# A change to a kernel

A Trainium2 kernel in Tile for eight cores. Each change is traced through the code before it is run; then its result is given, and at the end why.

## The inputs

From the reference program:

~~~python
D_MODEL = 1024
BATCH = 1
SEQ = 512
DEPTH = 1
HGRN_HEADS = 4
HGRN_HEAD_DIM = 128
HGRN_WIDTH = HGRN_HEADS * HGRN_HEAD_DIM
HGRN_CHUNK = 64
FOX_HEADS = 8
FOX_HEAD_DIM = 64
FOX_WIDTH = FOX_HEADS * FOX_HEAD_DIM
FOX_QBLOCK = 128
PEER_HEADS = 8
PEER_DK = 256
PEER_DK_HALF = PEER_DK // 2
N_KEYS = 128
N_EXPERTS = N_KEYS * N_KEYS
PEER_TOPK = 16
PEER_CHUNK = 128
RMS_EPS = 1e-6
_IN_SIZES = (HGRN_WIDTH, HGRN_WIDTH, HGRN_WIDTH, HGRN_WIDTH,
             FOX_WIDTH, FOX_WIDTH, FOX_WIDTH, FOX_HEADS,
             D_MODEL, D_MODEL)
IN_WIDTH = sum(_IN_SIZES)
IN_SPLITS = tuple(int(v) for v in np.cumsum(_IN_SIZES)[:-1])
kernel_name = "hgrn2_fox_gated_peer_block"
_drawn_inputs = setup_float32
def setup_float32(seed: int = 0) -> dict:
    key = jax.random.key(0)
    ks = jax.random.split(key, 16)
    f32 = jnp.float32
    nrm = lambda k, shape, s: jax.random.normal(k, shape, f32) * s
    return {
        "x": nrm(ks[0], (BATCH, SEQ, D_MODEL), 1.0),
        "norm_mix_w": 1.0 + nrm(ks[1], (DEPTH, D_MODEL), 0.02),
        "w_in": nrm(ks[2], (DEPTH, D_MODEL, IN_WIDTH), D_MODEL ** -0.5),
        "hgrn_lb_logits": nrm(ks[3], (DEPTH + 1, HGRN_WIDTH), 0.5),
        "hgrn_norm_w": 1.0 + nrm(ks[4], (DEPTH, HGRN_WIDTH), 0.02),
        "fox_f_bias": 2.0 + nrm(ks[5], (DEPTH, FOX_HEADS), 0.5),
        "w_branch_hgrn": nrm(ks[6], (DEPTH, HGRN_WIDTH, D_MODEL), HGRN_WIDTH ** -0.5),
        "w_branch_fox": nrm(ks[7], (DEPTH, FOX_WIDTH, D_MODEL), FOX_WIDTH ** -0.5),
        "w_out": nrm(ks[8], (DEPTH, D_MODEL, D_MODEL), D_MODEL ** -0.5),
        "norm_ffn_w": 1.0 + nrm(ks[9], (DEPTH, D_MODEL), 0.02),
        "peer_w_q": nrm(ks[10], (DEPTH, D_MODEL, PEER_HEADS * PEER_DK), D_MODEL ** -0.5),
        "peer_sub_keys": nrm(ks[11], (DEPTH, PEER_HEADS, 2, N_KEYS, PEER_DK_HALF), PEER_DK_HALF ** -0.5),
        "peer_u": nrm(ks[12], (DEPTH, N_EXPERTS, D_MODEL), D_MODEL ** -0.5),
        "peer_v": nrm(ks[13], (DEPTH, N_EXPERTS, D_MODEL), 0.5),
        "norm_final_w": 1.0 + nrm(ks[14], (D_MODEL,), 0.02),
    }
def setup_float32(seed=0):
    import zlib
    import numpy as np
    out = dict(_drawn_inputs(seed))
    spreads = {}
    factors = {'hgrn_norm_w': 3.012, 'norm_final_w': 2.874}
    for name, (base, spread) in spreads.items():
        noise = np.random.default_rng([zlib.crc32(name.encode()), seed]).standard_normal(out[name].shape)
        drawn = base * np.exp(spread * noise) if base else spread * noise
        out[name] = __import__('jax').numpy.asarray(drawn.astype(out[name].dtype))
    for name, factor in factors.items():
        out[name] = (out[name] * factor).astype(out[name].dtype)
    return out
def setup_inputs():
    return {k: jnp.asarray(v).astype(jnp.bfloat16) for k, v in setup_float32(0).items()}
~~~

## The kernel

This version passes the check below.

~~~python
import concourse.bass as bass
from concourse import mybir
from concourse.kernels.custom_comms.mesh import (
    tile_mesh_allgather_device,
    tile_mesh_alltoall_device,
    tile_mesh_einops_device,
    tile_mesh_reducescatter_device,
)
BF = mybir.dt.bfloat16
F32 = mybir.dt.float32
U32 = mybir.dt.uint32
A = mybir.AluOpType
AF = mybir.ActivationFunctionType
AX = mybir.AxisListType
RG = [list(range(8))]
ALL = ("core_a", "core_b", "hbm")
NQ = 4
def input_shard_spec():
    return {
        "hgrn_lb_logits": (None, ("core_a", "core_b")),
        "hgrn_norm_w": (None, ALL),
        "fox_f_bias": (None, ALL),
        "peer_w_q": (None, None, ALL),
        "peer_sub_keys": (None, ALL, None, None, None),
        "peer_u": (None, ALL, None),
        "peer_v": (None, ALL, None),
    }
def kernel(tc, ins, outs):
    nc = tc.nc
    V, S, G, PE, SP = nc.vector, nc.scalar, nc.gpsimd, nc.tensor, nc.sync
    pid = SP.partition_id()
    x = ins["x"]
    def later(inst, before):
        tc.add_manual_dep(inst.ins, before.ins.name, mybir.DependencyInfo(mybir.DependencyClass.NoSync, mybir.DependencyReason.DATA))
        return inst
    def after_dep(inst, before):
        tc.add_manual_dep(inst.ins, before.ins.name, mybir.DependencyInfo(mybir.DependencyClass.Sync, mybir.DependencyReason.DATA))
    w_in = ins["w_in"]
    with (
        tc.sbuf_pool(name="keep", bufs=1) as keep,
        tc.psum_pool(name="ps", bufs=1) as ps,
    ):
        def bank(dt=F32, tag="mx"):
            n = 512 if dt == F32 else 1024
            return ps.tile([128, n], dt, tag=tag, name=tag, bufs={"mx": 4, "ut": 2, "v": 2}[tag])
        ident = keep.tile([128, 128], BF, name="ident")
        G.memset(ident[:], 1.0)
        G.affine_select(ident[:], ident[:], pattern=[[-1, 128]], compare_op=A.is_equal, fill=0.0, base=0, channel_multiplier=1)
        epst = keep.tile([128, 1], F32, name="epst")
        V.memset(epst[:], 1e-6)
        mhalf = keep.tile([128, 4], F32, name="mhalf")
        V.memset(mhalf[:], -0.5)
        S.preload_act_table_set("silu_and_others")
        man = tc.manual_schedule(engines={V.engine, PE.engine})
        man.__enter__()
        peer_cm = tc.sbuf_pool(name="mixp", bufs=1)
        mp = peer_cm.__enter__()
        xt = [mp.tile([128, 1024], BF, name=f"x{i}", tag=f"x{i}") for i in range(4)]
        wn8 = mp.tile([8, 128], BF, name="wn8")
        for i in range(4):
            SP.dma_start(out=xt[i][:], in_=x[0, 128 * i:128 * i + 128, :])
            if i == 1:
                S.dma_start(out=wn8[:], in_=ins["norm_mix_w"][0].rearrange("(k p) -> k p", k=8))
        wst = mp.tile([128, 8, 712], BF, name="wst")
        wv = mp.tile([128, 8, 192], BF, name="wv")
        def wcols(off, n):
            return w_in[0, :, bass.ds(off, n)].rearrange("(k p) c -> p k c", p=128)
        head = (pid // 2) * 128
        par = (pid % 2) * 64
        SP.dma_start(out=wst[:, :, 200:328], in_=wcols(head + 512, 128))
        SP.dma_start(out=wst[:, :, 328:456], in_=wcols(head, 128))
        SP.dma_start(out=wst[:, :, 0:64], in_=wcols(pid * 64 + 2560, 64))
        SP.dma_start(out=wst[:, :, 64:65], in_=wcols(pid + 3584, 1))
        SP.dma_start(out=wst[:, :, 72:136], in_=wcols(pid * 64 + 2048, 64))
        SP.dma_start(out=wst[:, :, 136:200], in_=wcols(pid * 64 + 1536, 64))
        SP.dma_start(out=wv[:, :, 0:64], in_=wcols(head + 1088 - par, 64))
        SP.dma_start(out=wv[:, :, 64:128], in_=wcols(pid * 64 + 1024, 64))
        SP.dma_start(out=wv[:, :, 128:192], in_=wcols(pid * 64 + 3072, 64))
        SP.dma_start(out=wst[:, :, 456:584], in_=wcols(pid * 128 + 3592, 128))
        SP.dma_start(out=wst[:, :, 584:712], in_=wcols(pid * 128 + 4616, 128))
        lbt = mp.tile([128, 2], BF, name="lbt")
        S.dma_start(out=lbt[:], in_=ins["hgrn_lb_logits"].rearrange("a c -> c a"))
        nwt = mp.tile([128, 1], BF, name="nwt")
        S.dma_start(out=nwt[64:128, :], in_=ins["hgrn_norm_w"].rearrange("a c -> c a"))
        fbt = mp.tile([128, 1], BF, name="fbt")
        S.dma_start(out=fbt[64:65, :], in_=ins["fox_f_bias"][:, :])
        wq = keep.tile([128, 8, 256], BF, name="wq")
        SP.dma_start(out=wq[:], in_=ins["peer_w_q"][0].rearrange("(k p) n -> p k n", p=128))
        keys = keep.tile([128, 2, 128], BF, name="keys")
        SP.dma_start(out=keys[:], in_=ins["peer_sub_keys"][0, 0].rearrange("a n d -> n a d"))
        ut = keep.tile([128, 8, 2048], BF, name="ut")
        us = []
        def load_u(es, behind=None):
            for e in es:
                u = keep.tile([128, 1024], BF, tag="us", name="us", bufs=9)
                d = SP.dma_start(out=u[:], in_=ins["peer_u"][0, 128 * e:128 * e + 128, :])
                if behind is not None:
                    after_dep(d, behind)
                us.append(u)
        load_u(range(4))
        wab = mp.tile([128, 8, 1024], BF, name="wab")
        SP.dma_start(out=wab[0:64], in_=ins["w_branch_fox"][0].rearrange("(s p) n -> p s n", p=64))
        SP.dma_start(out=wab[64:128], in_=ins["w_branch_hgrn"][0].rearrange("(s p) n -> p s n", p=64))
        wout = mp.tile([128, 8, 1024], BF, name="wout")
        SP.dma_start(out=wout[:], in_=ins["w_out"][0].rearrange("(k p) n -> p k n", p=128))
        xown = mp.tile([128, 512], BF, name="xown")
        wfb = mp.tile([128, 512], BF, name="wfb")
        for hh in range(2):
            for q in range(NQ):
                SP.dma_start(out=xown[64 * hh + q:64 * hh + 64:4, :], in_=x[0, bass.ds(pid * 64 + 16 * q, 16), 512 * hh:512 * hh + 512])
            SP.dma_start(out=wfb[64 * hh:64 * hh + 64, :], in_=ins["norm_ffn_w"][0:1, 512 * hh:512 * hh + 512].partition_broadcast(64))
        load_u(range(4, 9))
        ones = mp.tile([128, 512], BF, name="ones")
        V.memset(ones[:], 1.0)
        pwarm = bank(F32, "v")
        def keep_warm(n):
            for _ in range(n):
                PE.matmul(pwarm[:], lhsT=ones[:, 0:128], rhs=ones[:], start=True, stop=True)
        keep_warm(7)
        xT = mp.tile([128, 8, 512], BF, name="xT")
        ssq = mp.tile([128, 4], F32, name="ssq")
        rst = mp.tile([128, 4], F32, name="rst")
        junk = mp.tile([128, 1024], BF, name="junk")
        identf = mp.tile([128, 128], F32, name="identf")
        fmask = mp.tile([128, 128], BF, name="fmask")
        V.memset(fmask[:], 0.0)
        hmask = mp.tile([128, 128], F32, name="hmask")
        V.memset(hmask[:], 0.0)
        for j in range(4):
            V.memset(hmask[32 * j:32 * j + 32, 32 * j:32 * j + 32], 1.0)
        V.tensor_copy(identf[:], ident[:])
        onef = mp.tile([128, 128], F32, name="onef")
        V.memset(onef[:], 1.0)
        pwn = bank(BF, "ut")
        PE.transpose(pwn[:, 0:8], wn8[:], ident[0:8, 0:8])
        wcol = mp.tile([128, 8], BF, name="wcol")
        V.tensor_copy(wcol[:], pwn[:, 0:8])
        pts = []
        for i in range(4):
            S.activation(junk[:], xt[i][:], AF.Square, accum_out=ssq[:, i:i + 1])
            pt = bank(BF)
            for k in range(8):
                PE.transpose(pt[:, 128 * k:128 * k + 128], xt[i][:, 128 * k:128 * k + 128], ident[:])
            keep_warm(1)
            V.tensor_tensor(xT[:, :, 128 * i:128 * i + 128], pt[:].rearrange("p (k t) -> p k t", k=8), wcol[:].unsqueeze(2).to_broadcast([128, 8, 128]), op=A.mult)
        pair = mp.tile([128, 128], F32, name="pair")
        G.tensor_copy(pair[:, 0:64], identf[:, 0:64])
        G.tensor_copy(pair[:, 64:128], identf[:, 64:128])
        G.tensor_copy(pair[64:128, 0:64], identf[64:128, 64:128])
        G.tensor_copy(pair[0:64, 64:128], identf[0:64, 0:64])
        for j in range(4):
            r = slice(32 * j, 32 * j + 32)
            G.affine_select(hmask[r, r], hmask[r, r], pattern=[[1, 32]], compare_op=A.is_ge, fill=0.0, base=0, channel_multiplier=-1)
        G.affine_select(fmask[:], fmask[:], pattern=[[-1, 128]], compare_op=A.is_ge, fill=1e30, base=0, channel_multiplier=1)
        stb = mp.tile([128, 4, 128], BF, name="stb")
        def proj(lo, n, parts=1, tag="mx", behind=None):
            p = bank(F32, tag)
            w = 512 // parts
            for c in range(0, 512, w):
                for k in range(8):
                    mm = PE.matmul(p[0:n, c:c + w], lhsT=wst[:, k, lo:lo + n], rhs=xT[:, k, c:c + w], start=(k == 0), stop=(k == 7))
                    if behind is not None and c + k == 0:
                        later(mm, behind)
            return p
        pf = proj(200, 128, parts=2)
        pq = bank()
        for k in range(4):
            PE.matmul(pq[:], lhsT=wst[:, k, 328:456], rhs=xT[:, k, :], start=(k == 0), stop=False)
        prb = bank(F32, "ut")
        dg = mp.tile([128, 4, 128], F32, name="dg", tag="thf")
        V.tensor_scalar(rst[:], ssq[:], 1.0 / 1024, 1e-6, op0=A.mult, op1=A.add)
        G.tensor_tensor(rst[:], rst[:], mhalf[:], op=A.pow)
        for i in range(4):
            V.tensor_scalar(dg[:, i, :], identf[:], rst[:, i:i + 1], None, op0=A.mult)
            PE.matmul(prb[:, 128 * i:128 * i + 128], lhsT=onef[:], rhs=dg[:, i, :], start=True, stop=True)
        rbc = mp.tile([128, 512], F32, name="rbc")
        S.copy(rbc[:], prb[:])
        for k in range(4, 8):
            PE.matmul(pq[:], lhsT=wst[:, k, 328:456], rhs=xT[:, k, :], start=False, stop=(k == 7))
        lb = mp.tile([128, 4], F32, name="lb")
        V.tensor_tensor(lb[:, 0:1], lbt[:, 0:1], lbt[:, 1:2], op=A.subtract)
        S.activation(lb[:, 1:2], lb[:, 0:1], AF.Tanh, scale=0.5)
        V.tensor_scalar(lb[:, 2:3], lb[:, 1:2], 0.25, 0.75, op0=A.mult, op1=A.add)
        V.tensor_scalar(lb[:, 3:4], lb[:, 1:2], -0.25, 0.25, op0=A.mult, op1=A.add)
        lbA, lbB = lb[:, 2:3], lb[:, 3:4]
        nfb = mp.tile([128, 1], F32, name="nfb")
        V.tensor_scalar(nfb[64:65, :], fbt[64:65, :], -1.0, None, op0=A.mult)
        nlbB = mp.tile([128, 1], F32, name="nlbB")
        V.tensor_scalar(nlbB[:], lbB, -1.0, None, op0=A.mult)
        man.__exit__(None, None, None)
        def perm(ap):
            return ap.rearrange("p (s q t) -> p s q t", s=8, q=4)
        def rs(out, p, lo=0, hi=128, **kw):
            return V.tensor_tensor(out, p[lo:hi, :], rbc[lo:hi, :], op=A.mult)
        thf = mp.tile([128, 512], F32, name="thf", tag="thf")
        rs(thf[:], pf)
        S.activation(thf[:], thf[:], AF.Tanh, scale=0.5)
        sqz = mp.tile([128, 512], F32, name="sqz", tag="sc", bufs=2)
        rs(sqz[:], pq)
        sq = mp.tile([128, 512], BF, name="sq")
        last_silu = S.activation(sq[:], sqz[:], AF.Silu)
        kk = mp.tile([128, 512], BF, name="kk")
        G.tensor_scalar(kk[:], thf[:], nlbB[:], lbB, op0=A.mult, op1=A.add)
        exp_set = later(S.preload_act_table_set("natural_log_exp_and_others"), last_silu)
        lf = mp.tile([128, 512], F32, name="lf", tag="x0")
        i0 = S.activation(lf[:], thf[:], AF.Ln, bias=lbA, scale=lbB)
        later(i0, exp_set)
        L = mp.tile([128, 16, 32], F32, name="L", tag="x1")
        Lscan = V.tensor_tensor_scan(L[:].rearrange("p c t -> p (c t)"), ones[:], lf[:], 0.0, op0=A.mult, op1=A.add)
        Lr = mp.tile([128, 16, 32], F32, name="Lr", tag="x2")
        V.tensor_tensor(Lr[:], L[:], L[:, :, 15:16].to_broadcast([128, 16, 32]), op=A.subtract)
        Lr2 = Lr[:].rearrange("p c t -> p (c t)")
        eq = mp.tile([128, 512], BF, name="eq")
        S.activation(eq[:], Lr2, AF.Exp)
        ek = mp.tile([128, 512], BF, name="ek")
        S.activation(ek[:], Lr2, AF.Exp, scale=-1.0)
        qd = mp.tile([128, 512], BF, name="qd")
        V.tensor_tensor(qd[:], sq[:], eq[:], op=A.mult)
        kd = mp.tile([128, 512], BF, name="kd")
        V.tensor_tensor(kd[:], kk[:], ek[:], op=A.mult)
        Fc = mp.tile([128, 15], F32, name="Fc")
        V.tensor_tensor(Fc[:].unsqueeze(2), L[:, 1:16, 15:16], L[:, 0:15, 15:16], op=A.subtract)
        S.activation(Fc[:], Fc[:], AF.Exp)
        qs = mp.tile([128, 15, 32], BF, name="qs")
        G.tensor_tensor(qs[:], qd[:, 32:512].rearrange("p (c t) -> p c t", c=15), Fc[:].unsqueeze(2).to_broadcast([128, 15, 32]), op=A.mult)
        pk = proj(0, 65)
        zf = mp.tile([128, 2, 512], F32, name="zf")
        z = zf[64:65]
        rs(z[:, 0, :], pk, 64, 65)
        S.activation(z[:, 1, :], z[:, 0, :], AF.Abs, bias=fbt[64:65, :])
        S.activation(z[:, 0, :], z[:, 0, :], AF.Relu, bias=nfb[64:65, :], scale=-1.0)
        fk = mp.tile([64, 512], BF, name="fk")
        rs(fk[:], pk, 0, 64)
        pqg = proj(72, 128)
        fq = mp.tile([64, 512], BF, name="fq")
        later(V.scalar_tensor_tensor(fq[:], pqg[0:64, :], -0.125, rbc[0:64, :], op0=A.mult, op1=A.mult), Lscan)
        gz = mp.tile([128, 512], F32, name="gz")
        V.tensor_tensor(gz[64:128].rearrange("p (s t q) -> p s q t", s=8, q=4), perm(pqg[64:128, :]), perm(rbc[64:128, :]), op=A.mult)
        i1 = S.activation(z[:, 1, :], z[:, 1, :], AF.Exp, scale=-1.0)
        later(i1, exp_set)
        S.activation(z[:, 1, :], z[:, 1, :], AF.Ln, bias=1.0)
        V.tensor_tensor(z[:, 0, :], z[:, 0, :], z[:, 1, :], op=A.add)
        V.tensor_tensor_scan(z[:, 1, :], ones[64:65, :], z[:, 0, :], 0.0, op0=A.mult, op1=A.subtract)
        va = mp.tile([128, 4, 192], BF, name="va")
        vh, vf = va[:, :, 0:128], va[:, :, 128:192]
        for i2 in range(2):
            pv = bank()
            for i in (2 * i2, 2 * i2 + 1):
                o = 192 * (i % 2)
                for k in range(8):
                    PE.matmul(pv[:, o:o + 192], lhsT=xT[:, k, 128 * i:128 * i + 128], rhs=wv[:, k, :], start=(k == 0), stop=(k == 7))
            for i in (2 * i2, 2 * i2 + 1):
                o = 192 * (i % 2)
                S.mul(va[:, i, :], pv[:, o:o + 192], rst[:, i:i + 1])
        ptk = bank(BF)
        for i in range(4):
            PE.transpose(ptk[:, 128 * i:128 * i + 128], kd[:, 128 * i:128 * i + 128], ident[:])
        kdn = mp.tile([128, 512], BF, name="kdn")
        V.tensor_copy(kdn[:], ptk[:, 0:512])
        psc = bank(F32, "ut")
        for i in range(4):
            PE.matmul(psc[:, 128 * i:128 * i + 128], lhsT=kd[:, 128 * i:128 * i + 128], rhs=qd[:, 128 * i:128 * i + 128], start=True, stop=True)
        Q = [None] * 16
        R = [None] * 16
        pkv = [bank() for _ in range(4)]
        for i in range(4):
            for j in range(4):
                r = slice(32 * j, 32 * j + 32)
                kv_end = PE.matmul(pkv[j][:, 128 * i:128 * i + 128], lhsT=kdn[r, 128 * i:128 * i + 128], rhs=vh[r, i, :], start=True, stop=True)
        for i in range(4):
            for j in range(4):
                c = 4 * i + j
                if c == 15:
                    break
                Q[c] = mp.tile([128, 128], F32, tag="Q", name="Q", bufs=4) if c < 14 else mp.tile([128, 128], BF, name="Q14")
                if c == 0:
                    Q0 = V.tensor_copy(Q[c][:], pkv[0][:, 0:128])
                else:
                    V.scalar_tensor_tensor(Q[c][:], Q[c - 1][:], Fc[:, c - 1:c], pkv[j][:, 128 * i:128 * i + 128], op0=A.mult, op1=A.add)
                R[c] = Q[c]
                if c < 14:
                    R[c] = mp.tile([128, 128], BF, tag="R", name="R", bufs=14)
                    (S.copy if c % 2 else G.tensor_copy)(R[c][:], Q[c][:])
        osq = mp.tile([128, 512], BF, name="osq")
        orr = mp.tile([128, 512], F32, name="orr", tag="thf")
        orp = mp.tile([128, 512], F32, name="orp", tag="x0")
        sg = mp.tile([128, 512], F32, name="sg", tag="x2")
        G.tensor_scalar(sg[64:128, :], gz[64:128, :], -80.0, None, op0=A.max)
        S.activation(sg[64:128, :], sg[64:128, :], AF.Exp, scale=-1.0)
        S.activation(sg[64:128, :], sg[64:128, :], AF.Ln, bias=1.0)
        S.activation(sg[64:128, :], sg[64:128, :], AF.Exp, scale=-1.0)
        G.tensor_tensor(sg[64:128, :], gz[64:128, :], sg[64:128, :], op=A.mult)
        ab = mp.tile([128, 8, 64], BF, name="ab")
        ab4 = ab[:].rearrange("p s (t q) -> p s q t", q=4)
        ot = mp.tile([128, 512], F32, name="ot", tag="x1")
        pcb = bank(F32, "v")
        PE.matmul(pcb[:], lhsT=onef[64:65, :], rhs=z[:, 1, :], start=True, stop=True)
        cb = mp.tile([128, 512], F32, name="cb", tag="x3")
        S.copy(cb[:], pcb[:])
        mxs = mp.tile([128, 16], F32, name="mxs")
        PT = mp.tile([128, 4, 4, 128], BF, name="PT")
        scs = [None] * 4
        def fox_scores(i):
            n = 128 * (i + 1)
            pS = bank(F32, "v")
            PE.matmul(pS[:, 0:n], lhsT=fq[:, 128 * i:n], rhs=fk[:, 0:n], start=True, stop=False)
            PE.matmul(pS[:, n - 128:n], lhsT=ident[:], rhs=fmask[:], start=False, stop=True)
            sc = mp.tile([128, 512], F32, tag="sc", name="sc", bufs=2)
            V.tensor_tensor_reduce(sc[:, 0:n], pS[:, 0:n], cb[:, 0:n], 1.0, 3e38, op0=A.add, op1=A.min, accum_out=mxs[:, i:i + 1])
            scs[i] = sc
        def fox_probs(i):
            n = 128 * (i + 1)
            P = mp.tile([128, 512], BF, tag="P", name="P", bufs=4)
            e = S.activation(P[:, 0:n], scs[i][:, 0:n], AF.Exp, scale=-1.0, bias=mxs[:, i:i + 1], accum_out=mxs[:, 4 + i:5 + i])
            dr = mp.tile([128, 128], BF, tag="dr", name="dr", bufs=2)
            V.reciprocal(mxs[:, 8 + i:9 + i], mxs[:, 4 + i:5 + i])
            V.tensor_scalar(dr[:], ident[:], mxs[:, 8 + i:9 + i], None, op0=A.mult)
            ptp = bank(F32, "ut")
            for j in range(i + 1):
                PE.matmul(ptp[:, 128 * j:128 * j + 128], lhsT=P[:, 128 * j:128 * j + 128], rhs=dr[:], start=True, stop=True)
            (V.tensor_copy if i == 3 else S.copy)(PT[:, 0:i + 1, i, :], ptp[:, 0:n].rearrange("p (j t) -> p j t", t=128))
            return e
        gab = mp.tile([128, 8, 2, 64], BF, name="gab")
        def gate(g):
            pg = proj(456 + 128 * g, 128, tag="ut")
            gc = mp.tile([128, 512], F32, name="gc", tag="gc", bufs=2)
            S.copy(gc[:], pg[:])
            return G.tensor_tensor(gab[:, :, g, :].rearrange("p s (t q) -> p s q t", q=4), perm(gc[:]), perm(rbc[:]), op=A.mult)
        fox_scores(0)
        fox_scores(1)
        gate(0)
        fox_scores(2)
        fox_scores(3)
        gates_done = gate(1)
        fox_probs(0)
        fox_probs(1)
        for hh in range(2):
            c = slice(256 * hh, 256 * hh + 256)
            po = bank(F32, ("v", "mx")[hh])
            if hh == 0:
                later(V.tensor_tensor(stb[:], psc[:].rearrange("p (i t) -> p i t", i=4), hmask[:].unsqueeze(1).to_broadcast([128, 4, 128]), op=A.mult), Q0)
            for i in (2 * hh, 2 * hh + 1):
                o = 128 * i - 256 * hh
                PE.matmul(po[:, o:o + 128], lhsT=vh[:, i, :], rhs=stb[:, i, :], start=True, stop=False)
                for j in range(4):
                    n = 4 * i + j
                    if n:
                        PE.matmul(po[:, o + 32 * j:o + 32 * j + 32], lhsT=R[n - 1][:], rhs=qs[:, n - 1, :], start=False, stop=(j == 3))
            S.activation(osq[:, c], po[:, 0:256], AF.Square)
            pss = bank(F32, ("v", "mx")[hh])
            PE.matmul(pss[:, 0:256], lhsT=ones[:, 0:128], rhs=osq[:, c], start=True, stop=True)
            S.activation(orr[64:128, c], pss[64:128, 0:256], AF.Ln, bias=epst[64:128, :], scale=1.0 / 128)
            last_norm = S.activation(orp[64:128, c].rearrange("p (s t q) -> p s q t", s=4, q=4), orr[64:128, c].rearrange("p (s q t) -> p s q t", s=4, q=4), AF.Exp, scale=-0.5)
            V.tensor_tensor(ot[64:128, c].rearrange("p (s t q) -> p s q t", s=4, q=4), po[64:128, 0:256].rearrange("p (s q t) -> p s q t", s=4, q=4), sg[64:128, c].rearrange("p (s t q) -> p s q t", s=4, q=4), op=A.mult)
            ab_last = V.scalar_tensor_tensor(ab[64:128, 4 * hh:4 * hh + 4].rearrange("p s t -> p (s t)"), ot[64:128, c], nwt[64:128, :], orp[64:128, c], op0=A.mult, op1=A.mult)
        fox_probs(2)
        last_exp = fox_probs(3)
        gr = mp.tile([128, 8, 2, 64], BF, name="gr")
        with tc.issue_after(gates_done.ins):
            tile_mesh_alltoall_device(tc, gr[:].rearrange("p s g t -> p s (g t)"), gab[:].rearrange("p s g t -> p s (g t)"), replica_groups=RG)
        pob = bank()
        for j in range(4):
            fox_end = PE.matmul(pob[0:64, 128 * j:512], lhsT=vf[:, j, :], rhs=PT[:, j, j:4, :].rearrange("p i t -> p (i t)"), start=(j == 0), stop=(j == 3))
        ab_done = S.copy(ab4[0:64], perm(pob[0:64, :]))
        wqT = keep.tile([128, 2, 1024], BF, name="wqT")
        keyT = keep.tile([128, 2, 128], BF, name="keyT")
        wsc = keep.tile([128, 8, 256], BF, name="wsc")
        def u_tiles(es, on, behind=None, evict_behind=None):
            for e, eng in zip(es, on):
                pu = bank(BF, ("ut", "v")[e % 2])
                for k in range(8):
                    tr = PE.transpose(pu[:, 128 * k:128 * k + 128], us[e][:, 128 * k:128 * k + 128], ident[:])
                    if k == 0 and behind is not None:
                        later(tr, behind)
                pu3 = pu[:].rearrange("p (k n) -> p k n", k=8)
                ev = (V.tensor_copy if eng == "v" else S.copy)(ut[:, :, 128 * e:128 * e + 128], pu3)
                if eng == "s":
                    later(ev, gr_done)
                if evict_behind is not None and evict_behind.ins.engine == ev.ins.engine:
                    later(ev, evict_behind)
        def key_tiles(behind):
            pkT = bank(BF, "ut")
            for p in range(2):
                tr = PE.transpose(pkT[:, 128 * p:128 * p + 128], keys[:, p, :], ident[:])
                if p == 0:
                    later(tr, behind)
            V.tensor_copy(keyT[:].rearrange("p a n -> p (a n)"), pkT[:, 0:256])
            for p in range(2):
                pt = bank(BF, "ut")
                for k in range(8):
                    PE.transpose(pt[:, 128 * k:128 * k + 128], wq[:, k, 128 * p:128 * p + 128], ident[:])
                V.tensor_copy(wqT[:, p, :], pt[:])
        def score_weights(behind, evict_behind):
            for k2 in range(4):
                pw = bank(F32, "ut")
                for kk2 in range(2):
                    k = 2 * k2 + kk2
                    for p in range(2):
                        mm = PE.matmul(pw[:, 256 * kk2 + 128 * p:256 * kk2 + 128 * p + 128], lhsT=wqT[:, p, 128 * k:128 * k + 128], rhs=keyT[:, p, :], start=True, stop=True)
                        if k2 + kk2 + p == 0:
                            later(mm, behind)
                later(S.copy(wsc[:, 2 * k2:2 * k2 + 2, :].rearrange("p k n -> p (k n)"), pw[:]), evict_behind)
        rab = mp.tile([128, 8, 64], BF, name="rab")
        tile_mesh_alltoall_device(tc, rab[:], ab[:], replica_groups=RG)
        gelu_set = later(later(S.preload_act_table_set("gelu_and_others"), ab_done), last_norm)
        gr_done = later(S.activation(gr[:], gr[:], AF.Tanh, scale=0.5), gelu_set)
        u_tiles(range(0, 4), "vvvs", fox_end, ab_last)
        key_tiles(fox_end)
        m1 = mp.tile([128, 8, 64], BF, name="m1")
        m2 = mp.tile([128, 8, 64], BF, name="m2")
        mg = mg0 = None
        for hh in range(2):
            pa, pb = bank(), bank()
            for k in range(4 * hh, 4 * hh + 4):
                o = 64 * (k % 4)
                for s in range(8):
                    PE.matmul(pa[:, o:o + 64], lhsT=wab[64:128, s, 128 * k:128 * k + 128], rhs=rab[64:128, s, :], start=(s == 0), stop=(s == 7))
                    mg0 = mg if k == 0 and s == 1 else mg0
                    mg = PE.matmul(pb[:, o:o + 64], lhsT=wab[0:64, s, 128 * k:128 * k + 128], rhs=rab[0:64, s, :], start=(s == 0), stop=(s == 7))
            ks = slice(4 * hh, 4 * hh + 4)
            V.scalar_tensor_tensor(m1[:, ks, :], gr[:, ks, 0, :], 1.0, pa[:, 0:256].rearrange("p (k t) -> p k t", k=4), op0=A.add, op1=A.mult)
            V.scalar_tensor_tensor(m2[:, ks, :], gr[:, ks, 1, :], 1.0, pb[:, 0:256].rearrange("p (k t) -> p k t", k=4), op0=A.add, op1=A.mult)
            V.tensor_tensor(m1[:, ks, :], m1[:, ks, :], m2[:, ks, :], op=A.add)
        load_u(range(9, 16), mg0)
        h2 = keep.tile([128, 512], F32, name="h2")
        ph = bank()
        for k in range(8):
            for hh in range(2):
                wo = PE.matmul(ph[64 * hh:64 * hh + 64, :], lhsT=m1[:, k, :], rhs=wout[:, k, 512 * hh:512 * hh + 512], start=(k == 0), stop=(k == 7))
        V.scalar_tensor_tensor(h2[:], ph[:], 0.5, xown[:], op0=A.mult, op1=A.add)
        st2 = keep.tile([128, 4], F32, name="st2")
        h2sq = S.activation(junk[:, 0:512], h2[:], AF.Square, accum_out=st2[:, 0:1])
        u_tiles(range(4, 6), "vs", wo, h2sq)
        pst = bank()
        st_mm = PE.matmul(pst[:, 0:1], lhsT=pair[:], rhs=st2[:, 0:1], start=True, stop=True)
        score_weights(st_mm, h2sq)
        u_tiles(range(6, 8), "vs", st_mm)
        V.tensor_scalar(st2[:, 1:2], pst[:, 0:1], 1.0 / 1024, 1e-6, op0=A.mult, op1=A.add)
        G.tensor_tensor(st2[:, 1:2], st2[:, 1:2], mhalf[:, 0:1], op=A.pow)
        h2d = nc.dram_tensor("h2d", [NQ, 16, 1024], F32)
        h2c = [keep.tile([128, 128], F32, name=f"h2c{q}") for q in range(NQ)]
        xn2 = mp.tile([128, 512], BF, name="xn2")
        V.scalar_tensor_tensor(xn2[:], h2[:], st2[:, 1:2], wfb[:], op0=A.mult, op1=A.mult)
        pt2 = bank(BF)
        for k in range(4):
            xtr = PE.transpose(pt2[:, 128 * k:128 * k + 128], xn2[:, 128 * k:128 * k + 128], ident[:])
        x2s = mp.tile([128, 8, 64], BF, name="x2s")
        V.tensor_copy(x2s[:].rearrange("p (h k) t -> p k h t", h=2), pt2[:, 0:512].rearrange("p (k h t) -> p k h t", k=4, h=2))
        x2 = keep.tile([128, 8, 512], BF, name="x2")
        tile_mesh_allgather_device(tc, x2[:].rearrange("p k (r t) -> p k r t", r=8), x2s[:], "R p k t -> S p k R t", replica_groups=RG)
        u_tiles(range(8, 16), "vsvvsvvs", xtr)
        peer_cm.__exit__(None, None, None)
        with tc.sbuf_pool(name="peer", bufs=1, reuse_waits="tile") as pp:
            iot = pp.tile([128, 128, 16], BF, name="iot")
            G.iota(iot[:], pattern=[[1, 128], [0, 16]], base=0, channel_multiplier=0, allow_small_or_imprecise_dtypes=True)
            iob = pp.tile([128, 16], F32, name="iob")
            G.iota(iob[:], pattern=[[1, 16]], base=0, channel_multiplier=0, allow_small_or_imprecise_dtypes=True)
            s0a = pp.tile([128, NQ, 256], F32, name="s0a")
            for q2 in range(2):
                pss2 = bank()
                for q in (2 * q2, 2 * q2 + 1):
                    for k in range(8):
                        mm = PE.matmul(pss2[:, 256 * (q % 2):256 * (q % 2) + 256], lhsT=x2[:, k, q::4], rhs=wsc[:, k, :], start=(k == 0), stop=(k == 7))
                        first_mm = mm if q + k == 0 else first_mm
                    S.copy(s0a[:, q, :], pss2[:, 256 * (q % 2):256 * (q % 2) + 256])
            vt = pp.tile([128, 16, 1024], BF, name="vt")
            for q in range(NQ):
                for hh in range(2):
                    d = SP.dma_start(out=h2d[q][:, 512 * hh:512 * hh + 512], in_=h2[64 * hh + q:64 * hh + 64:4, :])
                    after_dep(d, first_mm)
            for q in range(NQ):
                S.dma_start(out=h2c[q][:], in_=h2d[q].rearrange("t (b n) -> (t b) n", b=8))
            cidx = [None] * NQ
            def topk(q):
                s0 = s0a[:, q].rearrange("p (a n) -> p a n", a=2)
                s1 = pp.tile([128, 2, 128], F32, tag="s1", name="s1", bufs=1)
                vv = pp.tile([128, 2, 16], F32, tag="vv", name="vv", bufs=2)
                ix = pp.tile([128, 2, 16], U32, tag="ix", name="ix", bufs=2)
                two = range(2)
                for p in two:
                    V.max(vv[:, p, 0:8], s0[:, p, :])
                for p in two:
                    V.match_replace(s1[:, p, :], vv[:, p, 0:8], s0[:, p, :], -3e38)
                for p in two:
                    V.max(vv[:, p, 8:16], s1[:, p, :])
                for p in two:
                    V.max_index(ix[:, p, 0:8], vv[:, p, 0:8], s0[:, p, :])
                ca = pp.tile([128, 16, 16], F32, tag="ca", name="ca", bufs=1)
                V.tensor_tensor(ca[:], vv[:, 0, :].unsqueeze(2).to_broadcast([128, 16, 16]), vv[:, 1:2, :].to_broadcast([128, 16, 16]), op=A.add)
                for p in two:
                    V.max_index(ix[:, p, 8:16], vv[:, p, 8:16], s1[:, p, :])
                ixf = pp.tile([128, 2, 16], BF, tag="ixf", name="ixf", bufs=2)
                ca2 = ca[:].rearrange("p a b -> p (a b)")
                cb2 = pp.tile([128, 256], F32, tag="cb2", name="cb2", bufs=1)
                tv = pp.tile([128, 16], F32, tag="tv", name="tv", bufs=2)
                ti = pp.tile([128, 16], U32, tag="ti", name="ti", bufs=2)
                gt = pp.tile([128, 3, 16], F32, tag="gt", name="gt", bufs=2)
                gs = pp.tile([128, 2], F32, tag="gs", name="gs", bufs=2)
                V.max(tv[:, 0:8], ca2)
                V.tensor_copy(ixf[:], ix[:])
                V.match_replace(cb2[:], tv[:, 0:8], ca2, -3e38)
                V.max_index(ti[:, 0:8], tv[:, 0:8], ca2)
                V.max(tv[:, 8:16], cb2[:])
                jk = pp.tile([128, 2, 16], U32, tag="jk", name="jk", bufs=2)
                V.max_index(ti[:, 8:16], tv[:, 8:16], cb2[:])
                V.tensor_scalar(gt[:, 0, :], tv[:], tv[:, 0:1], None, op0=A.subtract)
                S.activation(gt[:, 0, :], gt[:, 0, :], AF.Tanh, scale=0.5)
                V.tensor_scalar(jk[:, 0, :], ti[:], 4, None, op0=A.logical_shift_right)
                V.tensor_scalar(jk[:, 1, :], ti[:], 15, None, op0=A.bitwise_and)
                eqt = pp.tile([128, 2, 16, 16], BF, tag="eqt", name="eqt", bufs=1)
                co = pp.tile([128, 3, 16], BF, tag="co", name="co", bufs=2)
                V.tensor_tensor(eqt[:], jk[:].unsqueeze(3).to_broadcast([128, 2, 16, 16]), iob[:].unsqueeze(1).unsqueeze(1).to_broadcast([128, 2, 16, 16]), op=A.is_equal)
                V.tensor_scalar(gt[:, 1, :], gt[:, 0, :], -1.0, 1.0, op0=A.mult, op1=A.add)
                V.tensor_tensor(eqt[:], eqt[:], ixf[:].unsqueeze(2).to_broadcast([128, 2, 16, 16]), op=A.mult)
                V.reciprocal(gt[:, 1, :], gt[:, 1, :])
                with nc.allow_low_precision(reason="exact small integers, one nonzero term each"):
                    V.tensor_reduce(co[:, 0:2, :], eqt[:], axis=AX.X, op=A.add)
                V.scalar_tensor_tensor(gt[:, 2, :], gt[:, 0, :], 1.0, gt[:, 1, :], op0=A.add, op1=A.mult)
                V.tensor_reduce(gs[:, 0:1], gt[:, 2, :], axis=AX.X, op=A.add)
                V.reciprocal(gs[:, 1:2], gs[:, 0:1])
                V.tensor_scalar(co[:, 2, :], gt[:, 2, :], gs[:, 1:2], None, op0=A.mult)
                rc = pp.tile([16, 8, 48], BF, tag="rc", name="rc", bufs=2)
                tile_mesh_einops_device(tc, rc[:], co[:].rearrange("p a b -> p (a b)"), rearrange="R (S i) c -> S i R c", replica_groups=RG, stream="idx")
                cidx[q] = rc
            grt = [None] * NQ
            hot = [None] * NQ
            def gates_a(q):
                rc = cidx[q]
                rt = pp.tile([16, 3, 128], BF, tag="rt", name="rt", bufs=2)
                V.tensor_copy(rt[:].rearrange("p v (r k) -> p r v k", r=8), rc[:].rearrange("p r (v k) -> p r v k", v=3))
                pti = bank(BF, "ut")
                for v in range(3):
                    PE.transpose(pti[:, 16 * v:16 * v + 16], rt[:, v, :], ident[0:16, 0:16])
                it = pp.tile([128, 3, 16], BF, tag="it", name="it", bufs=2)
                V.tensor_copy(it[:].rearrange("p v i -> p (v i)"), pti[:, 0:48])
                oq = pp.tile([128, 128, 16], BF, tag="oq", name="oq", bufs=2)
                op_ = pp.tile([128, 128, 16], BF, tag="op", name="op", bufs=2)
                V.tensor_tensor(oq[:], iot[:], it[:, 1:2, :].to_broadcast([128, 128, 16]), op=A.is_equal)
                V.tensor_tensor(op_[:], iot[:], it[:, 0:1, :].to_broadcast([128, 128, 16]), op=A.is_equal)
                V.tensor_tensor(op_[:], op_[:], it[:, 2:3, :].to_broadcast([128, 128, 16]), op=A.mult)
                hot[q] = (oq, op_)
            def gates_b(q):
                oq, op_ = hot[q]
                gsd = pp.tile([128, 8, 16, 16], BF, tag="gsd", name="gsd", bufs=2)
                for t4 in range(4):
                    pg = bank(F32, "ut")
                    for t in range(4):
                        i = 4 * t4 + t
                        PE.matmul(pg[:, 128 * t:128 * t + 128], lhsT=oq[:, :, i], rhs=op_[:, :, i], start=True, stop=True)
                    S.copy(gsd[:, :, :, 4 * t4:4 * t4 + 4].rearrange("p s a t -> p (s a) t"), pg[:].rearrange("p (t e) -> p e t", t=4))
                gq = pp.tile([128, 8, 256], BF, tag="gq", name="gq", bufs=NQ)
                tile_mesh_alltoall_device(tc, gq[:], gsd[:].rearrange("p s a t -> p s (a t)"), replica_groups=RG, stream="g")
                grt[q] = gq
            at = pp.tile([128, 16, 4, 128], BF, name="at", tag="at")
            last_mm = [None]
            def upart(es):
                for e in es:
                    pu = bank()
                    for k in range(8):
                        mm = PE.matmul(pu[:], lhsT=ut[:, k, 128 * e:128 * e + 128], rhs=x2[:, k, :], start=(k == 0), stop=(k == 7))
                    if e < 8:
                        d = SP.dma_start(out=vt[:, 2 * e:2 * e + 2, :], in_=ins["peer_v"][0, 256 * e:256 * e + 256, :].rearrange("(a p) d -> p a d", p=128))
                        after_dep(d, first_mm if e == 0 else last_mm[0])
                    last_mm[0] = mm
                    S.activation(at[:, e].rearrange("p q m -> p m q"), pu[:].rearrange("p (m q) -> p m q", q=4), AF.Gelu)
            wts = [None] * NQ
            def weigh(q, hh):
                if hh == 0:
                    wts[q] = pp.tile([128, 16, 8, 16], BF, tag="wt", name="wt", bufs=2)
                es = slice(8 * hh, 8 * hh + 8)
                V.tensor_tensor(wts[q][:, es], at[:, es, q, :].rearrange("p a (r t) -> p a r t", r=8), grt[q][:].rearrange("p r (a t) -> p a r t", a=16)[:, es], op=A.mult)
            def vhalf(q, ys, hh, mid=None):
                wt = wts[q]
                py = bank(F32, "v")
                for e in range(16):
                    if e == 8 and mid is not None:
                        mid()
                    PE.matmul(py[:], lhsT=wt[:, e].rearrange("p r t -> p (r t)"), rhs=vt[:, e, 512 * hh:512 * hh + 512], start=(e == 0), stop=(e == 15))
                (S.copy if hh == 0 else V.tensor_copy)(ys[:, 512 * hh:512 * hh + 512], py[:])
            def vsend(q, ys):
                yr = pp.tile([128, 128], BF, tag="yr", name="yr", bufs=2)
                tile_mesh_reducescatter_device(tc, yr[:], ys[:], "R (S t) (b n) -> S (t b) n", {"b": 8}, replica_groups=RG)
                return yr
            def finish(q, yr):
                V.tensor_tensor(h2c[q][:], h2c[q][:], yr[:], op=A.add)
                jk2 = pp.tile([128, 128], BF, tag="jk2", name="jk2", bufs=2)
                st3 = pp.tile([128, 3], F32, tag="st3", name="st3", bufs=2)
                S.activation(jk2[:], h2c[q][:], AF.Square, accum_out=st3[:, 0:1])
                prs = bank()
                PE.matmul(prs[:, 0:1], lhsT=blk[:].rearrange("p g j -> p (g j)"), rhs=st3[:, 0:1], start=True, stop=True)
                V.tensor_scalar(st3[:, 1:2], prs[:, 0:1], 1.0 / 1024, 1e-6, op0=A.mult, op1=A.add)
                G.tensor_tensor(st3[:, 2:3], st3[:, 1:2], mhalf[:, 0:1], op=A.pow)
                yo = pp.tile([128, 128], BF, tag="yo", name="yo", bufs=2)
                V.scalar_tensor_tensor(yo[:], h2c[q][:], st3[:, 2:3], wlb[:], op0=A.mult, op1=A.mult)
                ya = pp.tile([128, 8, 128], BF, tag="ya", name="ya", bufs=2)
                tile_mesh_allgather_device(tc, ya[:], yo[:], "R p f -> S p R f", replica_groups=RG, stream="ag")
                SP.dma_start(out=outs[0][0].rearrange("(r q t) (b n) -> q (t b) r n", r=8, q=4, b=8)[q], in_=ya[:])
            blk = pp.tile([128, 16, 8], F32, name="blk")
            G.memset(blk[:], 1.0)
            G.affine_select(blk[:], blk[:], pattern=[[-8, 16], [0, 8]], compare_op=A.is_ge, fill=0.0, base=0, channel_multiplier=1)
            G.affine_select(blk[:], blk[:], pattern=[[8, 16], [0, 8]], compare_op=A.is_ge, fill=0.0, base=7, channel_multiplier=-1)
            man = tc.manual_schedule(engines={V.engine})
            man.__enter__()
            yst = [pp.tile([128, 1024], BF, tag="ys", name="ys", bufs=2) for _ in range(2)] * 2
            topk(0)
            upart(range(0, 4))
            topk(1)
            upart(range(4, 6))
            gates_a(0)
            upart(range(6, 8))
            gates_b(0)
            topk(2)
            upart(range(8, 11))
            gates_a(1)
            upart(range(11, 13))
            gates_b(1)
            weigh(0, 0)
            topk(3)
            wlb = pp.tile([128, 128], BF, name="wlb")
            for t in range(16):
                d = SP.dma_start(out=wlb[8 * t:8 * t + 8, :], in_=ins["norm_final_w"].rearrange("(b n) -> b n", b=8))
                after_dep(d, last_mm[0])
            upart(range(13, 16))
            weigh(0, 1)
            gates_a(2)
            vhalf(0, yst[0], 0)
            weigh(1, 0)
            weigh(1, 1)
            gates_b(2)
            gates_a(3)
            vhalf(0, yst[0], 1)
            y0 = vsend(0, yst[0])
            gates_b(3)
            vhalf(1, yst[1], 0)
            weigh(2, 0)
            weigh(2, 1)
            vhalf(1, yst[1], 1)
            y1 = vsend(1, yst[1])
            man.__exit__(None, None, None)
            man = tc.manual_schedule(engines={V.engine, PE.engine, G.engine})
            man.__enter__()
            vhalf(2, yst[2], 0, mid=lambda: finish(0, y0))
            weigh(3, 0)
            weigh(3, 1)
            vhalf(2, yst[2], 1, mid=lambda: finish(1, y1))
            y2 = vsend(2, yst[2])
            vhalf(3, yst[3], 0)
            vhalf(3, yst[3], 1, mid=lambda: finish(2, y2))
            y3 = vsend(3, yst[3])
            finish(3, y3)
            man.__exit__(None, None, None)
~~~

## The check

Each version is built for the chip and then run in the instruction-level simulator with its race detector on. The run must end, and the outputs must be finite and agree with the reference within bounds. A version can fail by a data race, a semaphore race, a deadlock, NaN or inf, wrong values, a read of memory that it has not written, or a refusal by the build. The simulator fills memory that was never written with NaN and refuses most reads of bytes that still belong to an earlier tile. Tile gives a tile its slot at its first write; tiles of one tag take their slots in the order in which the code first writes them, while other ready work may be reordered; a deadlock over slots is found when the kernel is built.

## Change 1, to the kernel above

~~~diff
--- before.py
+++ after.py
@@ -129,6 +129,8 @@
         for j in range(4):
             V.memset(hmask[32 * j:32 * j + 32, 32 * j:32 * j + 32], 1.0)
         V.tensor_copy(identf[:], ident[:])
+        ident2 = mp.tile([128, 128], BF, name="ident2")
+        V.tensor_scalar(ident2[:], ident[:], 2.0, None, op0=A.mult)
         onef = mp.tile([128, 128], F32, name="onef")
         V.memset(onef[:], 1.0)
         pwn = bank(BF, "ut")
@@ -361,6 +363,9 @@
         pob = bank()
         for j in range(4):
             fox_end = PE.matmul(pob[0:64, 128 * j:512], lhsT=vf[:, j, :], rhs=PT[:, j, j:4, :].rearrange("p i t -> p (i t)"), start=(j == 0), stop=(j == 3))
+        pwarm2 = bank()
+        for _ in range(24):
+            PE.matmul(pwarm2[:, 0:128], lhsT=ones[:, 0:128], rhs=ones[:, 0:128], start=True, stop=True)
         ab_done = S.copy(ab4[0:64], perm(pob[0:64, :]))
         wqT = keep.tile([128, 2, 1024], BF, name="wqT")
         keyT = keep.tile([128, 2, 128], BF, name="keyT")
@@ -406,6 +411,8 @@
         gr_done = later(S.activation(gr[:], gr[:], AF.Tanh, scale=0.5), gelu_set)
         u_tiles(range(0, 4), "vvvs", fox_end, ab_last)
         key_tiles(fox_end)
+        ph = bank()
+        PE.matmul(ph[:], lhsT=ident2[:], rhs=xown[:], start=True, stop=False)
         m1 = mp.tile([128, 8, 64], BF, name="m1")
         m2 = mp.tile([128, 8, 64], BF, name="m2")
         mg = mg0 = None
@@ -423,24 +430,22 @@
             V.tensor_tensor(m1[:, ks, :], m1[:, ks, :], m2[:, ks, :], op=A.add)
         load_u(range(9, 16), mg0)
         h2 = keep.tile([128, 512], F32, name="h2")
-        ph = bank()
         for k in range(8):
             for hh in range(2):
-                wo = PE.matmul(ph[64 * hh:64 * hh + 64, :], lhsT=m1[:, k, :], rhs=wout[:, k, 512 * hh:512 * hh + 512], start=(k == 0), stop=(k == 7))
-        V.scalar_tensor_tensor(h2[:], ph[:], 0.5, xown[:], op0=A.mult, op1=A.add)
+                wo = PE.matmul(ph[64 * hh:64 * hh + 64, :], lhsT=m1[:, k, :], rhs=wout[:, k, 512 * hh:512 * hh + 512], start=False, stop=(k == 7))
         st2 = keep.tile([128, 4], F32, name="st2")
-        h2sq = S.activation(junk[:, 0:512], h2[:], AF.Square, accum_out=st2[:, 0:1])
+        h2sq = S.activation(junk[:, 0:512], ph[:], AF.Square, scale=0.5, accum_out=st2[:, 0:1])
         u_tiles(range(4, 6), "vs", wo, h2sq)
         pst = bank()
         st_mm = PE.matmul(pst[:, 0:1], lhsT=pair[:], rhs=st2[:, 0:1], start=True, stop=True)
         score_weights(st_mm, h2sq)
         u_tiles(range(6, 8), "vs", st_mm)
-        V.tensor_scalar(st2[:, 1:2], pst[:, 0:1], 1.0 / 1024, 1e-6, op0=A.mult, op1=A.add)
+        V.tensor_scalar(st2[:, 1:2], pst[:, 0:1], 4.0 / 1024, 4e-6, op0=A.mult, op1=A.add)
         G.tensor_tensor(st2[:, 1:2], st2[:, 1:2], mhalf[:, 0:1], op=A.pow)
         h2d = nc.dram_tensor("h2d", [NQ, 16, 1024], F32)
         h2c = [keep.tile([128, 128], F32, name=f"h2c{q}") for q in range(NQ)]
         xn2 = mp.tile([128, 512], BF, name="xn2")
-        V.scalar_tensor_tensor(xn2[:], h2[:], st2[:, 1:2], wfb[:], op0=A.mult, op1=A.mult)
+        later(V.tensor_scalar(h2[:], ph[:], 0.5, None, op0=A.mult), V.scalar_tensor_tensor(xn2[:], ph[:], st2[:, 1:2], wfb[:], op0=A.mult, op1=A.mult))
         pt2 = bank(BF)
         for k in range(4):
             xtr = PE.transpose(pt2[:, 128 * k:128 * k + 128], xn2[:, 128 * k:128 * k + 128], ident[:])
@@ -456,13 +461,12 @@
             iob = pp.tile([128, 16], F32, name="iob")
             G.iota(iob[:], pattern=[[1, 16]], base=0, channel_multiplier=0, allow_small_or_imprecise_dtypes=True)
             s0a = pp.tile([128, NQ, 256], F32, name="s0a")
-            for q2 in range(2):
+            for q in range(NQ):
                 pss2 = bank()
-                for q in (2 * q2, 2 * q2 + 1):
-                    for k in range(8):
-                        mm = PE.matmul(pss2[:, 256 * (q % 2):256 * (q % 2) + 256], lhsT=x2[:, k, q::4], rhs=wsc[:, k, :], start=(k == 0), stop=(k == 7))
-                        first_mm = mm if q + k == 0 else first_mm
-                    S.copy(s0a[:, q, :], pss2[:, 256 * (q % 2):256 * (q % 2) + 256])
+                for k in range(8):
+                    mm = PE.matmul(pss2[:, 0:256], lhsT=x2[:, k, q::4], rhs=wsc[:, k, :], start=(k == 0), stop=(k == 7))
+                    first_mm = mm if q + k == 0 else first_mm
+                S.copy(s0a[:, q, :], pss2[:, 0:256])
             vt = pp.tile([128, 16, 1024], BF, name="vt")
             for q in range(NQ):
                 for hh in range(2):
@@ -569,11 +573,11 @@
                     wts[q] = pp.tile([128, 16, 8, 16], BF, tag="wt", name="wt", bufs=2)
                 es = slice(8 * hh, 8 * hh + 8)
                 V.tensor_tensor(wts[q][:, es], at[:, es, q, :].rearrange("p a (r t) -> p a r t", r=8), grt[q][:].rearrange("p r (a t) -> p a r t", a=16)[:, es], op=A.mult)
-            def vhalf(q, ys, hh, mid=None):
+            def vhalf(q, ys, hh, mid=None, at_e=8):
                 wt = wts[q]
                 py = bank(F32, "v")
                 for e in range(16):
-                    if e == 8 and mid is not None:
+                    if e == at_e and mid is not None:
                         mid()
                     PE.matmul(py[:], lhsT=wt[:, e].rearrange("p r t -> p (r t)"), rhs=vt[:, e, 512 * hh:512 * hh + 512], start=(e == 0), stop=(e == 15))
                 (S.copy if hh == 0 else V.tensor_copy)(ys[:, 512 * hh:512 * hh + 512], py[:])
@@ -592,9 +596,9 @@
                 G.tensor_tensor(st3[:, 2:3], st3[:, 1:2], mhalf[:, 0:1], op=A.pow)
                 yo = pp.tile([128, 128], BF, tag="yo", name="yo", bufs=2)
                 V.scalar_tensor_tensor(yo[:], h2c[q][:], st3[:, 2:3], wlb[:], op0=A.mult, op1=A.mult)
-                ya = pp.tile([128, 8, 128], BF, tag="ya", name="ya", bufs=2)
-                tile_mesh_allgather_device(tc, ya[:], yo[:], "R p f -> S p R f", replica_groups=RG, stream="ag")
-                SP.dma_start(out=outs[0][0].rearrange("(r q t) (b n) -> q (t b) r n", r=8, q=4, b=8)[q], in_=ya[:])
+                ya = ut[0:16, 4 * (q % 2):4 * (q % 2) + 4, :].rearrange("p k n -> p (k n)").rearrange("p (r d) -> p r d", r=8)
+                tile_mesh_allgather_device(tc, ya, yo[:], "R (t b) n -> S t R (b n)", {"b": 8}, replica_groups=RG, stream="ag")
+                SP.dma_start(out=outs[0][0].rearrange("(r q t) d -> q t r d", r=8, q=4)[q], in_=ya)
             blk = pp.tile([128, 16, 8], F32, name="blk")
             G.memset(blk[:], 1.0)
             G.affine_select(blk[:], blk[:], pattern=[[-8, 16], [0, 8]], compare_op=A.is_ge, fill=0.0, base=0, channel_multiplier=1)
@@ -645,7 +649,7 @@
             vhalf(2, yst[2], 1, mid=lambda: finish(1, y1))
             y2 = vsend(2, yst[2])
             vhalf(3, yst[3], 0)
-            vhalf(3, yst[3], 1, mid=lambda: finish(2, y2))
+            vhalf(3, yst[3], 1, mid=lambda: finish(2, y2), at_e=4)
             y3 = vsend(3, yst[3])
             finish(3, y3)
             man.__exit__(None, None, None)
~~~

### Trace

1. Inventory in diff order.
 - `ident2` [128,128] BF in `mp`, written by V.
 - `pwarm2`, tag `mx`, 24 matmuls of 128 columns.
 - `ph` moves ahead of the branch merge and is opened by `ident2`×`xown`; the 16 `wout` matmuls become `start=False`.
 - `h2sq` reads `ph` with `scale=0.5`; constants become 4/1024 and 4e-6; `xn2` reads `ph`; `h2` is evicted behind `xn2`.
 - `pss2`: four `mx` banks of 256 columns instead of two full ones.
 - `vhalf` gains `at_e`; the last call uses 4.
 - `ya` becomes a view of `ut`, with a new gather pattern and output rearrange; tag `ya` goes.

2. `ident2`. `V.tensor_scalar(ident2[:], ident[:], 2.0, ...)` is SBUF to SBUF in bf16 and gives exactly 2 on the diagonal. `ident` is written by G earlier, and a Tile dependency orders the read. V is under manual scheduling here; the instruction needs only `ident`, as the line above it does, so V's order gains no new wait. The cost is 256 bytes a partition. The helpers' staging is not printed, so no space total can be formed; the peer pool shrinks by two 2048-byte `ya` slots.

3. `pwarm2`. Who reads it? Nobody, as with `pwarm`. Each matmul has `start=True` and writes columns 0:128 of one bank; `ones` [128,512] BF was filled by memset. The matmuls are in one queue and write one private bank, so no other engine collides. The tile is released after the 24th.

4. `mx` order with four slots: ..., po(hh=1), pss(hh=1), pob, pwarm2, ph, pa0, pb0, pa1, pb1, pst, pt2, then four pss2. Can `ph`, now held across the merge, starve it?
 - `ph` first needs `ident2` and `xown` only, with one older slot freed.
 - hh=0: ph, pa0, pb0 live, three slots once pob and pwarm2 are gone. pob is freed by `ab_done`, which the alltoall into `rab` already needs.
 - hh=1: pa1 takes the fourth. pb1 needs pa0 or pb0, released by the `m1`/`m2` operations, which depend only on hh=0 matmuls and `gr`. Those precede pa1 in the code.
 - pst needs one of the merge banks, free once `m1` is summed; pt2 likewise. `ph` is freed by `xn2` and the `h2` eviction, neither of which needs a further `mx` bank beyond pst.
 No cycle over slots.

5. Accumulation in `ph`. `PE.matmul(ph[:], lhsT=ident2[:], rhs=xown[:], start=True, stop=False)` covers 128 partitions × 512 columns, the whole bank. The Trainium skill says `first_mm` clears the bank's bits over the written quadrants, and matmuls without it add where the bit is set. All four quadrants and all 512 columns are set by this matmul. Then k=0, hh=0 adds to partitions 0:64, hh=1 to 64:128; k=7 ends both. Nothing else starts a group in that bank while `ph` lives, since each tile owns a bank. Could a `wout` matmul go before the opener? It touches the same tile, and it needs `m1`; the write dependency keeps it behind. Operands: K=128, bf16 both, N=512, M=64 at partition 0 or 64, all legal.

6. `xown` bytes: rows `64*hh+q` step 4, sixteen rows for q=0..3 and both hh, so 128 rows × 512. All are written by DMA before the matmul through a Tile dependency.

7. Arithmetic. `ph` = 2x + m, so 0.5·ph = x + 0.5m, the old `h2`. `h2sq` sums (0.5·ph)², as before. The `pair` matmul adds the two halves. Then 4·(mean+1e-6), raised to −0.5, gives half of the old factor; `xn2` = ph·(r/2)·w equals h2·r·w. `st2[:, 1:2]` has no other reader. Each V instruction has one PSUM tensor input: `ph`; `wfb` and the scalar are SBUF. The ACT and V reads of `ph` share one bank, and Tile serialises pairs of engines there.

8. `later(V.tensor_scalar(h2...), V.scalar_tensor_tensor(xn2...))`. Python evaluates the `h2` eviction first, then `xn2`, and the edge makes the earlier-traced one follow the later. Does that close a cycle? `xn2` needs `ph`, `st2`, `wfb`; none comes from `h2`. The two only read `ph`, so no opposite data edge exists. V is not under manual scheduling there: the first `man.__exit__` is far above and the next entry is in the peer pool. The edge is given by name and drawn at compile time. How the builder treats a forward name is not printed; nothing printed shows a refusal.

9. Readers of `h2`: the `h2d` DMAs only, with a Tile dependency on the eviction and `after_dep(d, first_mm)`. `first_mm` does not depend on `h2`. `u_tiles(range(4, 6), "vs", wo, h2sq)`: the `s` eviction follows `h2sq`, which needs `wo`; consistent.

10. `pss2`: q=0..3, each bank with k=0 start and k=7 stop, columns 0:256, copied to `s0a[:, q, :]`. `q + k == 0` holds once, so `first_mm` is bound before use. Four banks follow pt2 in `mx`; each is freed by `S.copy`, which waits on its matmuls. `upart` then takes them in turn.

11. `ya` view: `ut[0:16, 0:4, :]` for q=0 and 2, `ut[0:16, 4:8, :]` for 1 and 3. [16,4,2048] flattens to 8192 and splits to [16,8,1024] BF, contiguous. Is `ut` still wanted? Its readers are the transposes' successors, `upart(0..15)`, all written before `finish(0)`; a Tile WAR dependency on the same tile holds the gather back. Peers write into it remotely, so the ready signal must follow this core's reads; the helper's body is not printed, but it is handed the `ut` access pattern as output, as `x2` was. q=2 against q=0: the output DMA's read of the same bytes is tracked within one tile. No cycle: no `upart` depends on a `finish`.

12. Gather shape. `yo` partitions are (t b) as in `h2d[q].rearrange("t (b n) -> (t b) n")`; "R (t b) n -> S t R (b n)" puts row t, rank R, column b·128+n. Does the source step partitions in a non-leading dim? The Trainium skill warns such a DMA mis-addresses. Here t steps 8 rows and b one row, so (t b) merges into a single step-1 dim of 128; the destination [16][8][128] steps partitions only in t. A legal form exists with the sides split differently; which one the helper emits is not printed. The printed reducescatter already asks for the mirror-image map with the same `{"b": 8}` argument.

13. Output: "(r q t) d -> q t r d"[q] is [16,8,1024], matching `ya`; token r·64+16q+t as before, column b·128+n.

14. `at_e=4`: `finish(2, y2)` sits before e=4. `y2` is sent after `vhalf(2, ..., 1)`, so its wait needs nothing from `vhalf(3, 1)`. PE's `prs` uses an `mx` bank while `py` stays open in a `v` bank. `yr` has two slots: y2 needs finish(0), y3 needs finish(1), both earlier. Every core has the same order.

15. Weighing. No certain fault. The riskiest access is the remote gather into `ut`, closed by all `upart` reads preceding `finish(0)` on the tracked tile `ut`. Residual risks are the forward-named edge and the helper's descriptors for (t b). The forecast is a pass.

Verdict before the run: it passes the check (chance of passing: 77 in 100).

### Result

The version deadlocked.

~~~text
concourse.bass_interp.DeadlockException: Deadlock detected!
Core 0, ins I-1016, InstTensorScalarPtr from kernel.py::448 deadlocked waiting for instruction I-1017, InstTensorScalarPtr from kernel.py::448 to start in instruction I-1016
Core 0, ins I-1017, InstTensorScalarPtr from kernel.py::448 deadlocked waiting for instruction I-1016, InstTensorScalarPtr from kernel.py::448 to start in instruction I-1017
Core 0, ins I-1019, InstMatmult from kernel.py::451 deadlocked waiting for instruction I-1017, InstTensorScalarPtr from kernel.py::448 to complete in instruction I-1019
Core 0, ins I-1020, InstMatmult from kernel.py::451 deadlocked waiting for instruction I-1017, InstTensorScalarPtr from kernel.py::448 to complete in instruction I-1020
Core 0, ins I-1020, InstMatmult from kernel.py::451 deadlocked waiting for instruction I-1019, InstMatmult from kernel.py::451 to start in instruction I-1020
Core 0, ins I-1021, InstMatmult from kernel.py::451 deadlocked waiting for instruction I-1019, InstMatmult from kernel.py::451 to start in instruction I-1021
Core 0, ins I-1022, InstMatmult from kernel.py::451 
~~~

## Trying a fix

Step 8 saw the forward-named edge but found no cycle. I-1016 is the `h2` eviction, traced first, waiting by `later` for I-1017, the `xn2` instruction, to start. I-1017 waits for I-1016 to start, likely by Vector queue order. Trace `xn2` first and keep the edge.

~~~diff
--- before.py
+++ after.py
@@ -446,5 +446,6 @@
         h2c = [keep.tile([128, 128], F32, name=f"h2c{q}") for q in range(NQ)]
         xn2 = mp.tile([128, 512], BF, name="xn2")
-        later(V.tensor_scalar(h2[:], ph[:], 0.5, None, op0=A.mult), V.scalar_tensor_tensor(xn2[:], ph[:], st2[:, 1:2], wfb[:], op0=A.mult, op1=A.mult))
+        xn2_done = V.scalar_tensor_tensor(xn2[:], ph[:], st2[:, 1:2], wfb[:], op0=A.mult, op1=A.mult)
+        later(V.tensor_scalar(h2[:], ph[:], 0.5, None, op0=A.mult), xn2_done)
         pt2 = bank(BF)
         for k in range(4):
~~~

With `xn2` traced first, the edge and the Vector order point the same way, so the two-instruction cycle is gone and the transposes can start. `xn2` needs nothing from `h2`. No tile, slot or byte is added. Every other `later` names an instruction traced earlier. The gather into `ut`, with its (t b) mapping, comes after the deadlock and may hide a second fault; that remains the main risk. Chance of passing: 79 in 100.

The patched version passed the check.

The pass confirms that creating `xn2` first ends the cycle; it does not settle "likely by Vector queue order", and the patched version was not run on a chip. The patch cures the fault and gives up nothing: the eviction still follows `xn2`. The retained `later` was not tested alone and may repeat an order already held. The gather into `ut` passed too. No other printed `later` needs mending.

## Why change 1 failed

The rule that decides the case is that an added edge must not oppose an order already held between the same two instructions; the message shows that such an order existed. No printed line says whether it comes from Vector's queue or from two accesses to one PSUM tile kept as written. Before the change, `xn2` read `h2`, so the data edge agreed with the order of creation and no `later` joined the two.

On a chip. The build stops while the instructions are being ordered, so no program exists and nothing reaches a chip.

The trace in hindsight. Step 8 went wrong. It asked "Does that close a cycle?", saw correctly that the `h2` eviction is traced first, and answered "The two only read `ph`, so no opposite data edge exists". Even with no opposite data edge, another order can hold between two instructions of one engine. Its remark that V is outside manual scheduling there is true, but does not exclude such an order.

The printed code gave a sign: in every other call, `before` was made earlier than `inst`, and this is the only reversed one. Step 8 left that to "How the builder treats a forward name is not printed". Step 15 kept "the forward-named edge" as a residual risk, yet ranked the gather into `ut` above it; its "No certain fault" was wrong. The patched version passed with that gather unchanged, and with the slot order of step 4 unchanged.

To carry over. When an ordering edge is added between two instructions of one engine, check which is created first, counting Python's argument order. If the edge makes the first-created wait for the second, look for an order already held the other way, even when both only read the same PSUM tile.
